# A change to a kernel

A Trainium2 kernel in raw Bass. Each change is traced through the code before it is run; then its result is given, and at the end why.

## The inputs

From the reference program:

~~~python
D_MODEL = 1024
BATCH = 1
SEQ = 256
DEPTH = 2
HEAD_DIM = 64
ROT_DIM = HEAD_DIM // 4
ROPE_THETA = 500000.0
EPS = 1e-6
Q_BLOCK = 128
A_HEADS = 4
IDX_HEADS = 8
IDX_DIM = 64
INDEX_TOPK = 256
B_HEADS = 4
MOBA_BLOCK = 256
MOBA_TOPK = 3
MOBA_Q_CHUNK = 16
C_HEADS = 4
C_VDIM = 2 * HEAD_DIM
D_FF = 2816
WIDTH_A = A_HEADS * HEAD_DIM
WIDTH_B = B_HEADS * HEAD_DIM
WIDTH_C = C_HEADS * C_VDIM
MIX_WIDTH = WIDTH_A + WIDTH_B + WIDTH_C
IN_SPLITS = (A_HEADS * HEAD_DIM, HEAD_DIM, HEAD_DIM, IDX_HEADS * IDX_DIM, IDX_DIM, IDX_HEADS,
             B_HEADS * HEAD_DIM, B_HEADS * HEAD_DIM, B_HEADS * HEAD_DIM,
             C_HEADS * 2 * HEAD_DIM, C_HEADS * 2 * HEAD_DIM, C_HEADS * C_VDIM,
             D_MODEL, D_MODEL, D_MODEL)
IN_WIDTH = sum(IN_SPLITS)
GDN_HEADS = 8
GDN_DK = 128
GDN_DV = 128
GDN_CONV = 4
CHUNK = 64
CNV_CH = 1024
CNV_K = 31
W_Q = GDN_HEADS * GDN_DK
W_K = GDN_HEADS * GDN_DK
W_V = GDN_HEADS * GDN_DV
W_Z = GDN_HEADS * GDN_DV
W_BETA = GDN_HEADS
def setup_inputs(seed=0):
    out = dict(first_inputs(seed))
    for name, value in second_inputs(seed + 1).items():
        if name != "x":
            out[name + "_2"] = value
    return out
def setup_inputs(seed=0):
    import zlib
    import numpy as np
    out = dict(_drawn_inputs(seed))
    spreads = {}
    factors = {'ffn1_norm_pre_2': 3.247,
     'ffn1_norm_post_2': 4.784,
     'mix_norm_post_2': 3.25,
     'gdn_norm_w_2': 11.846,
     'cnv_pw1_b_2': 4.087,
     'cnv_ln_g_2': 9.733,
     'cnv_ln_b_2': 4.214,
     'ffn2_norm_pre_2': 4.865,
     'ffn2_norm_post_2': 20.233,
     'cnv_b_o_2': 7.399}
    for name, (base, spread) in spreads.items():
        noise = np.random.default_rng([zlib.crc32(name.encode()), seed]).standard_normal(out[name].shape)
        drawn = base * np.exp(spread * noise) if base else spread * noise
        out[name] = __import__('jax').numpy.asarray(drawn.astype(out[name].dtype))
    for name, factor in factors.items():
        out[name] = (out[name] * factor).astype(out[name].dtype)
    return out
~~~

## The kernel

This version passes the check below. Parts that the changes do not touch are left out, as marked.

~~~python
import math
from contextlib import ExitStack
import numpy as np
import concourse.bass as bass
from concourse import mybir
F32 = mybir.dt.float32
F32R = mybir.dt.float32r
I32 = mybir.dt.int32
ALU = mybir.AluOpType
ACT = mybir.ActivationFunctionType
AX = mybir.AxisListType
P = 128
D = 1024
KB = D // P
S = 256
QT = S // P
# ... lines 17 to 24 left out
HD = 64
# ... lines 26 to 38 left out
QA, KA, VA, QI, KI, WI = 0, 256, 320, 384, 896, 960
QB, KBC, VB, QC, KC, VC, GATES = 968, 1224, 1480, 1736, 2248, 2760, 3272
# ... lines 41 to 51 left out
MIX1_TILES = [("VC", VC, 512), ("SA", QA, 456), ("QI", QI, 512), ("VB", VB, 256), ("BB", QB, 512), ("QC", QC, 512),
              ("KC", KC, 512)]
N_PROJ = len(MIX1_TILES)
MIX1_TILES += [("GATE", GATES + 256 * i, 256) for i in range(12)]
SA_FRONT, SA_BACK = 384, 72
PART_WIDTHS = {FFN_TILES + 4 * i + m: 2 * n for i, (_, _, n) in enumerate(MIX1_TILES[:N_PROJ]) for m in range(4) if n < 512}
LAST_PARTS = {n: FFN_TILES + 4 * i + 3 for i, (n, _, _) in enumerate(MIX1_TILES[:N_PROJ]) if n[0] != "V"}
# ... lines 59 to 65 stand in the diff
MIX2_TILES = ([(f"GLU_{n}{i}", c + 512 * i, 512) for i in range(2) for n, c in (("G", M_GLU + D), ("A", M_GLU))]
              + [(f"QKV{i}", M_QKV + 512 * i, 512) for i in range(6)]
              + [(f"GATE{i}", M_GATES + 512 * i, 512) for i in range(4)]
              + [(f"Z{i}", M_Z + 512 * i, 512) for i in range(2)])
FILL = [n for n, _, _ in MIX2_TILES if n[0] in "GZ" and n[:3] != "GLU"]
UNITS = [(g, q) for g in ("B", "C0", "C1", "A") for q in range(QT)]
INDEX_HEADS = [(0, (0, 2, 4, 6)), (0, (1, 3, 5, 7)), (1, (0, 2)), (1, (1, 3)), (1, (4, 6)), (1, (5, 7))]
class Track:
    def __init__(self, sem, plan, name, env, once=False):
        self.sem, self.names, self.env, self.count, self.once = sem, [], env, 0, once
        self.plan = plan.setdefault(name, [])
    def did(self, event):
        if event not in self.names:
            self.names.append(event)
        assert not self.plan or self.plan[self.count % len(self.plan)] == event, event
        self.count += 1
        return 1
    def at(self, event, lay=None):
        if event not in self.plan:
            self.env.missing.append((self, event))
            return 1
        lay = 0 if self.once else self.env.lay if lay is None else lay
        return lay * len(self.plan) + self.plan.index(event) + 1
# ... lines 89 to 110 left out
def program(nc, a, out, plan):
    env = Env()
    counted = bool(plan)
    env.lay, env.missing = 0, []
    tracks = {}
    with ExitStack() as ctx:
        def sb(name, shape, dt=F32):
            return ctx.enter_context(nc.sbuf_tensor(name, [P] + shape, dt))[:]
        def sem(name):
            return ctx.enter_context(nc.semaphore(name))
# ... lines 121 to 129 left out
        sq = sb("sq", [KB, S])
# ... lines 131 to 160 left out
        PS = ctx.enter_context(nc.psum_tensor("PS", [P, 8, 512], F32))
# ... lines 162 to 190 left out
        def bank(b, at=0, to=512):
            return PS[:, b, at:to]
# ... lines 193 to 203 left out
        def view(width):
            at = off[0]
            off[0] += width
            assert off[0] <= WIDE, off[0]
            return W[:, at:at + width]
# ... lines 209 to 289 left out
        def load_post(sp, s, lay, key):
            sp.wait_ge(x_upd, 4 * s + 4)
            sp.dma_start(post, a[key][lay].unsqueeze(0).to_broadcast([P, D])).then_inc(post_in, 16)
# ... lines 293 to 295 left out
        def load_step(sp, t, w, name, c, n):
            if name == "SA":
                for m in range(4):
                    dst = slot(t.slot())[:, 0:2 * n].rearrange("p (k n) -> p k n", k=2)
                    ks = slice(2 * m, 2 * m + 2)
                    load_parts(sp, t, [(dst[:, :, 0:SA_FRONT], w[:, ks, QA:QA + SA_FRONT]),
                                       (dst[:, :, SA_FRONT:n], w[:, ks, KI:KI + SA_BACK])])
            elif name == "VB":
# ... lines 304 to 310 left out
        def _(sp):
# ... lines 312 to 346 left out
                sp.wait_ge(x_upd, 4 * 3 * LAYERS * BLOCKS + (1 + b))
                sp.dma_start(ov[:, q, h], x[:, q, h]).then_inc(out_done, 16)
            sp.wait_ge(out_done, 16 * 4)
        off[0] = 0
        ybuf = view(2 * QT * 512).rearrange("p (i t n) -> p i t n", i=2, t=QT)
        va = view(QT * HD).rearrange("p (t n) -> p t n", t=QT)
# ... lines 353 to 359 stand in the diff
        ibias = [view(P), view(S)]
        smb = view(2 * 1024).rearrange("p (i n) -> p i n", i=2)
        ptb = view(2 * 1024).rearrange("p (i n) -> p i n", i=2)
        nmax = view(8).rearrange("p (i n) -> p i n", i=2)
# ... lines 364 to 370 stand in the diff
        off[0] = 0
        conv = view(KB * S).rearrange("p (k s) -> p k s", k=KB)
        ab = view(2 * S).rearrange("p (i s) -> p i s", i=2)
        lg = view(4 * S).rearrange("p (i s) -> p i s", i=4)
        gtok = view(QT * 8).rearrange("p (t h) -> p t h", t=QT)
        ngtok = view(QT * 8).rearrange("p (t h) -> p t h", t=QT)
# ... lines 377 to 399 left out
        acc = lambda m, b0=0: bank(b0 + m // 2, (m % 2) * S, (m % 2 + 1) * S)
        pair = lambda b: PS[:, b, :].rearrange("p (i s) -> p i s", i=2)
# ... lines 402 to 413 left out
        def high(e, t, n=1):
            for _ in range(n):
                s_ = t.slot()
                e.wait_ge(landed[s_], t.landed())
                e.wait_ge(used, t.number() + 1)
                dst, src = part_views(t, wh)
                act_(dst, src, ACT.Copy).then_inc(hi_ready, 1)
                t.k += 1
        def low(e, t, n=1, engine=None):
            for _ in range(n):
# ... lines 424 to 451 left out
        def by_head(ap):
            return ap.rearrange("p t (h d) -> p t h d", d=HD)
        mm = nc.tensor.matmul
        act_ = nc.scalar.activation
        v_ = nc.vector
# ... lines 457 to 543 left out
        def pe_ffn(pe, t, ff, s, tag, first_at, by_half=False, between=lambda: None, down_at=None, inner=lambda: None):
# ... lines 545 to 593 left out
            def ready(c):
# ... lines 595 to 598 left out
                if down_at is not None:
                    down_at(c)
            pe_down_tok(pe, t, FB, hblk, ready, (ff[0], tag + ".dn"), by_half, between, inner)
        def pe_mix1(pe, t, tr, so, s, lay):
            def values(name, n, q, m, i, frees):
                for kk in range(2):
# ... lines 605 to 608 left out
                    one, ins = three(bank(BANK_OF[name] + q, 0, n), xblk(k, q * P, (q + 1) * P), w, k == 0, k == KB - 1)
# ... lines 610 to 613 left out
            def gate(between=lambda: None):
# ... lines 615 to 625 left out
                                             (m, j, k2) == (0, 0, 0), (m, k2) == (1, 3))
                            if j == 0 and k2 == 0:
                                one.then_inc(used, 1)
                    t.k += 1
                    if m == 0:
                        between()
# ... lines 632 to 638 stand in the diff
                    for q in range(QT):
                        o = i % 2 * S + q * P
                        ins = nc.tensor.transpose(bank(4 + i // 2, o, o + P), ybuf[:, c % 2, q, i * P:(i + 1) * P], ident[:])
                ins.then_inc(tr[0].sem, tr[0].did("t." + name))
            def index(j):
# ... lines 644 to 650 stand in the diff
                    for p_, h in enumerate(pair_):
                        r = slice(p_ * HD, (p_ + 1) * HD)
                        ins = mm(bank(6 + p_, i_ * nk, (i_ + 1) * nk),
                                 heads[r, 2 + h // 2, q * P:(q + 1) * P], heads[r, 0, 0:nk], start=True, stop=True)
                ins.then_inc(tr[0].sem, tr[0].did(f"index{j + 1}"))
            def after(name, m):
                if (name, m) == ("QI", 2):
                    turn("SA")
                elif (name, m) == ("VB", 2):
                    turn("QI")
                elif (name, m) == ("BB", 0):
                    index(0)
                elif (name, m) == ("QC", 0):
                    index(2)
                elif (name, m) == ("QC", 2):
                    turn("BB")
                elif (name, m) == ("KC", 0):
                    index(4)
                elif (name, m) == ("KC", 2):
                    turn("QC")
            def free(name):
# ... lines 672 to 678 stand in the diff
                elif name == "QC":
                    pe.wait_ge(tr[1].sem, tr[1].at("cp.VB"))
                elif name == "KC":
                    pe.wait_ge(tr[2].sem, tr[2].at("y.BB"))
            for name, _, width in MIX1_TILES[:N_PROJ]:
                if name == "VC":
# ... lines 685 to 699 left out
                        if m < 3:
                            after(name, m)
                ins.then_inc(tr[0].sem, tr[0].did("p." + name))
            gate()
            maps = {"A": [(6 + i, 1, c) for c in range(2) for i in range(2)],
                    "B": [(8 + i, 10 + i, c) for c in range(2) for i in range(2)],
# ... lines 706 to 712 stand in the diff
                    if j == 1:
                        pe.wait_ge(tr[1].sem, tr[1].at("hd.KC"))
                    if j >= 2:
                        pe.wait_ge(so[2].sem, so[2].at(f"sm{j - 1}"))
                    nk = P * (q + 1)
                    for m in (0, 2, 1, 3):
                        qb, kb, half = maps[gr][m]
                        r = slice(half * HD, (half + 1) * HD)
                        o = (m % 2) * nk
                        ins = mm(bank((6 if j == 0 else 4) + half, o, o + nk), heads[r, qb, q * P:(q + 1) * P],
                                 heads[r, kb, 0:nk], start=True, stop=True)
                    ins.then_inc(so[0].sem, so[0].did(f"s{j}"))
                if j == 0:
                    gate(lambda: turn("KC"))
# ... lines 727 to 747 left out
                if j >= 2:
# ... lines 749 to 758 left out
                    for m, kb in order:
                        if gr == "A":
                            v, r, blk = va[:, kb, :], slice((m // 2) * HD, (m // 2 + 1) * HD), m % 2
                        elif gr == "B":
# ... lines 763 to 801 left out
        def pe_beta_decay(pe, s):
            pe.wait_ge(m2[2].sem, m2[2].at("ba.l"))
            for k in range(KB):
                pe.wait_ge(xl_made, part_of(s, 1, k))
                w = [z[:, k].rearrange("p i n -> p (i n)") for z in (ba_h, ba_l)]
                _, ins = three(PS[0:40, 4, 0:S], w, xblk(k), k == 0, k == KB - 1)
# ... lines 808 to 820 left out
        def pe_mix2(pe, t, s):
# ... lines 822 to 855 left out
            for n in range(2, 6):
                pe.wait_ge(m2[1].sem, m2[1].at(f"cp.QKV{n - 2}"))
# ... lines 858 to 862 left out
            pe_down(pe, t, 0, 8, lambda k: (oh[:, k, :], ol[:, k, :]), ready_a, (m2[0], "ya"),
                    lambda: pe.wait_ge(m2[1].sem, m2[1].at("cp.Z1")))
# ... lines 865 to 873 left out
        def pe_delta(pe, t):
# ... lines 875 to 878 left out
            def fill():
                name, m = FILL[fills[0] // 4], fills[0] % 4
                fills[0] += 1
                if m == 0:
                    prev = "QKV5" if name == FILL[0] else FILL[FILL.index(name) - 1]
                    pe.wait_ge(m2[1].sem, m2[1].at("cp." + prev))
# ... lines 885 to 894 left out
            for g in range(2):
                q_, k_, v_h = (lambda h, c, o_=o_: heads[:, o_ + 4 * g + h, c * P:(c + 1) * P] for o_ in (0, 8, 16))
                for c in range(QT):
# ... lines 898 to 905 left out
                    elif c == 0:
                        pe.wait_ge(m2[1].sem, m2[1].at("cp.QKV4"))
# ... lines 908 to 1008 left out
            pe.wait_ge(cv[2].sem, cv[2].at("sq.all"))
# ... lines 1010 to 1046 left out
        def _(pe):
# ... lines 1048 to 1071 left out
        def act_rstd(e, tr, tag, src, scale, eps, n, i=0, ready=None, name=None):
            r_ = rstd[:, i, 0:n]
            act_(r_, src, ACT.Ln, bias=consts[:, eps:eps + 1], scale=scale).then_inc(
                tr[1].sem, tr[1].did(f"{tag}.ln"))
            e.wait_ge(tr[1].sem, tr[1].at(f"{tag}.ln"))
            act_(r_, r_, ACT.Exp, scale=-0.5).then_inc(
                tr[1].sem, tr[1].did(f"{tag}.rstd"))
        def act_parts(e, tr, dst, src, made, name):
            for b in range(4):
                e.wait_ge(*made(b))
                act_(blk2(dst, b), blk2(src, b), ACT.Copy).then_inc(tr[1].sem, tr[1].did(f"{name}{b}"))
        def act_xh(e, s, q, ks, gain):
            for k in ks:
                e.wait_ge(xt_done, 8 * s + 4 * q + k // 2 + 1)
                act_(xh[:, k, q * P:(q + 1) * P], xt_bank(s, q, k), ACT.Identity, scale=gain(k)).then_inc(xh_made, 1)
        def act_sum(e, tr, name, col, src, spare, scale):
            act_(spare, src, ACT.Square, scale=scale, accum_out=ss[:, col:col + 1]).then_inc(tr[1].sem, tr[1].did(name))
        def act_root(e, tr, lay, made, tag, col, n=1, bias=None):
# ... lines 1090 to 1098 left out
        def act_post(e, tr, lay, tag, q, made, scale=1.0):
# ... lines 1100 to 1105 left out
        def act_post_by_half(e, tr, lay, tag, made):
# ... lines 1107 to 1118 left out
            act_(r_, r_, ACT.Exp, scale=-0.5, bias=consts[:, 2:3]).then_inc(tr[1].sem, tr[1].did(f"{tag}.1.rstd"))
        def act_mix_in(e, t, tr, s, gain, post=None):
# ... lines 1121 to 1136 left out
            else:
# ... lines 1138 to 1144 left out
                for b in (2, 3):
                    act_(tok(sqt, b), tok(x, b), ACT.Copy, scale=rs[:, 1:2]).then_inc(xn_made, 1)
            act_xh(e, s, 1, range(KB), gain)
        def act_ffn(e, t, ff, tr, s, tag, gain, post=None, midway=lambda: None, more=1, chunk=lambda c: None):
            if s == 0:
# ... lines 1150 to 1158 left out
                act_(small[:], bank(3, 0, SMALL), ACT.Copy).then_inc(pro_act.sem, pro_act.did("small"))
# ... lines 1160 to 1180 left out
            def silu(c):
                for q in range(QT):
# ... lines 1183 to 1187 left out
                    act_(act2[:, c % 2, q, :], bank(GU_BANKS[c % 3][q], 0, CHUNK), ACT.Silu, scale=rs[:, q:q + 1]).then_inc(
                        ff[1].sem, ff[1].did(f"{tag}.g{c}.{q}"))
            def turned(c):
                e.wait_ge(ff[0].sem, ff[0].at(f"{tag}.ht{c}"))
                act_(hh[:, 2 * c * S:(2 * c + 2) * S], bank(4 + c % 2), ACT.Copy).then_inc(
# ... lines 1193 to 1204 left out
        def act_mix1(e, t, tr, so):
            def made(name):
                e.wait_ge(tr[0].sem, tr[0].at("p." + name))
                return PS[:, BANK_OF[name]:BANK_OF[name] + 2, :]
            def square(name):
                n = NORMED[name]
                act_(sqh(TURNED.index(name) % 2, n), made(name)[:, :, 0:n], ACT.Square).then_inc(
                    tr[1].sem, tr[1].did("sq." + name))
            def root(name):
                n = QT * NORMED[name] // HD
                c = TURNED.index(name) % 2
                e.wait_ge(tr[2].sem, tr[2].at("ss." + name))
                act_rstd(e, tr, name, head_ss[:, c, 0:n], 1.0 / HD, 0, n, c)
            def take(name):
                e.wait_ge(tr[0].sem, tr[0].at("t." + name))
                at = 0
                for to, n, r in HEADS_OUT[name]:
                    src = PS[:, 4:6, :].rearrange("p b n -> p (b n)")[:, at:at + n * S]
                    dst = heads[:, to:to + n, :].rearrange("p b s -> p (b s)")
                    if r is None:
                        ins = act_(dst, src, ACT.Copy)
                    else:
                        ins = act_(dst, src, ACT.Identity, scale=small[:, 6 * env.lay + r:6 * env.lay + r + 1])
                    at += n * S
                ins.then_inc(tr[1].sem, tr[1].did("hd." + name))
# ... lines 1230 to 1256 stand in the diff
            high(e, t, 2)
            relu(0)
            relu(1)
            high(e, t, 2)
            square("BB")
            for name, before, j in (("QC", "BB", 2), ("KC", "QC", 4)):
# ... lines 1263 to 1265 left out
                relu(j)
                relu(j + 1)
# ... lines 1268 to 1272 left out
            root("KC")
            high(e, t, 1)
            g = [0]
            def gate(parts=2):
# ... lines 1277 to 1280 left out
                act_(hidb(2 * k, 2), bank(2 + k % 2), ACT.Tanh, scale=0.5).then_inc(so[1].sem, so[1].did(f"gate{k}"))
            gate(0)
            for j in range(len(UNITS) + 2):
                if j < len(UNITS):
                    nk = P * (UNITS[j][1] + 1)
                    high(e, t, 2)
                    e.wait_ge(so[2].sem, so[2].at(f"nm{j}"))
                    for m in range(4):
                        z = smb[:, j % 2, m * nk:(m + 1) * nk]
                        ins = act_(z, z, ACT.Exp, bias=nmax[:, j % 2, m:m + 1], accum_out=rsum[:, j % 2, m:m + 1])
                    ins.then_inc(so[1].sem, so[1].did(f"e{j}"))
                if j == 0:
                    take("KC")
                gate(0 if j < len(UNITS) else 2)
                if 1 <= j <= len(UNITS):
# ... lines 1296 to 1299 left out
                    src = PS[:, 6:8, :].rearrange("p b n -> p (b n)")
                    act_(ptb[:, u % 2, 0:n], src[:, 0:n], ACT.Copy).then_inc(so[1].sem, so[1].did(f"pt{u}"))
                if j >= 2:
# ... lines 1303 to 1306 left out
                    act_(oT1[:, b0:b0 + 2, q * P:(q + 1) * P], pair((u // 2) % 2)[:, :, q * P:(q + 1) * P],
                         ACT.Copy).then_inc(so[1].sem, so[1].did(f"o{u}"))
# ... lines 1309 to 1312 left out
                    if gr == "B" and q == 1:
                        e.wait_ge(so[1].sem, so[1].at(f"o{u}"))
                        act_(blk2(oh, 1), blk2(oT1, 1), ACT.Copy).then_inc(so[1].sem, so[1].did("oh1"))
# ... lines 1316 to 1318 left out
            act_(blk2(oh, 0), blk2(oT1, 0), ACT.Copy).then_inc(so[1].sem, so[1].did("oh0"))
# ... lines 1320 to 1325 left out
            for i in range(2):
                e.wait_ge(so[2].sem, so[2].at(f"nc{i}"))
                act_(blk2(oh, 2 + i), blk2(oT1, 2 + i), ACT.Copy).then_inc(so[1].sem, so[1].did(f"oh{2 + i}"))
            high(e, t, 4)
            for b in range(4):
                e.wait_ge(tr[2].sem, tr[2].at(f"mc{b}"))
                act_(blk2(xh, b), bank(4 + b), ACT.Copy).then_inc(tr[1].sem, tr[1].did(f"mh{b}"))
# ... lines 1333 to 1336 left out
        def act_ba():
# ... lines 1338 to 1340 left out
            act_(ba_h[:, :, 4, :], ba_raw[:, :, 1, :], ACT.Copy).then_inc(m2[1].sem, m2[1].did("ba.h"))
        def act_mix2(e, t):
# ... lines 1343 to 1346 left out
            def square(n):
# ... lines 1348 to 1350 left out
                act_(sq[:, n % 2 * 4:n % 2 * 4 + 4, :], heads[:, 4 * n:4 * n + 4, :], ACT.Square).then_inc(
# ... lines 1352 to 1370 left out
            act_(ab[0:8, 1, :], PS[0:8, 4, 0:S], ACT.Tanh, scale=0.5).then_inc(m2[1].sem, m2[1].did("cp.BETA"))
            high(e, t, 3)
            e.wait_ge(m2[2].sem, m2[2].at("absa"))
            act_(lg[AROWS, 1, :], lg[AROWS, 0, :], ACT.Exp, scale=-1.0).then_inc(m2[1].sem, m2[1].did("sp.e"))
# ... lines 1375 to 1381 left out
            act_(gtok, bank(4, 0, 16).rearrange("p (t h) -> p t h", t=QT), ACT.Copy).then_inc(m2[1].sem, m2[1].did("gtok"))
            act_(ngtok, bank(4, 0, 16).rearrange("p (t h) -> p t h", t=QT), ACT.Copy, scale=-1.0).then_inc(m2[1].sem, m2[1].did("ngtok"))
            act_(bgtok, bank(4, 0, 16).rearrange("p (t h) -> p t h", t=QT), ACT.Exp).then_inc(m2[1].sem, m2[1].did("egtok"))
            act_(btok, bank(5, 0, 16).rearrange("p (t h) -> p t h", t=QT), ACT.Copy).then_inc(m2[1].sem, m2[1].did("btok"))
            high(e, t, 3)
            tables(SILU_TANH)
            for n in range(6):
# ... lines 1389 to 1406 left out
                act_(qpad[:, n % 2, :, CTAPS - 1:], both_banks((n + 1) % 2 * 2).rearrange("p (b s) -> p b s", b=4), ACT.Copy).then_inc(
                    m2[1].sem, m2[1].did(f"cp.QKV{n}"))
            act_delta(e, t, lambda: silu(5))
        def act_delta(e, t, last_silu):
# ... lines 1411 to 1415 left out
            def copy(dst, b, n):
                act_(dst, four(b), ACT.Copy).then_inc(dl[1].sem, dl[1].did(n))
            def fill(read_first=False):
# ... lines 1419 to 1422 left out
                if m == 3:
# ... lines 1424 to 1429 left out
                    ins.then_inc(m2[1].sem, m2[1].did("cp." + name))
# ... lines 1431 to 1441 left out
            for g in range(2):
# ... lines 1443 to 1451 left out
                for c in range(QT):
                    wp(f"{g}.tr0.{c}")
                    act_(Tc[c], bank(3 + 2 * c, 0, S).rearrange("p (h n) -> p h n", h=4), ACT.Copy).then_inc(
# ... lines 1455 to 1458 left out
                for l in range(1, 6):
                    for c in range(QT):
                        wp(f"{g}.m{l}.{c}")
                        act_(m1n[c], blocks(2 + 2 * c, 32), ACT.Copy).then_inc(dl[1].sem, dl[1].did(f"{g}.mc{l}.{c}"))
                        if l > 1:
                            wp(f"{g}.tr{l - 1}.{c}")
                            act_(Uc[c], blocks(3 + 2 * c, HD), ACT.Copy).then_inc(dl[1].sem, dl[1].did(f"{g}.U{l - 1}.{c}"))
                    if l <= 3 - g:
                        fill()
                for c in range(QT):
                    wp(f"{g}.m6.{c}")
                    act_(m1[c][half[1]], blocks(2 + 2 * c, HD)[half[1]], ACT.Copy).then_inc(
# ... lines 1471 to 1482 left out
                if g == 1:
                    e.wait_ge(cv[0].sem, cv[0].at("mean.sum"))
                    act_(bank(6, 0, S), bank(6, 0, S), ACT.Copy, scale=1.0 / D).then_inc(cv[1].sem, cv[1].did("mean"))
# ... lines 1486 to 1489 left out
                if g == 1:
                    for k in range(4):
                        e.wait_ge(cv[2].sem, cv[2].at(f"cent{k}"))
                        act_(lnsq[k], blk2(conv, k), ACT.Square).then_inc(cv[1].sem, cv[1].did(f"ln.sq{k}"))
# ... lines 1494 to 1501 left out
            def root(i):
                e.wait_ge(dl[0].sem, dl[0].at(f"os{i}"))
                z = bank(NORM_BANKS[i])
                act_(z, z, ACT.Ln, bias=consts[:, 0:1], scale=1.0 / P).then_inc(dl[1].sem, dl[1].did(f"o{i}.ln"))
                e.wait_ge(dl[1].sem, dl[1].at(f"o{i}.ln"))
                act_(z, z, ACT.Exp, scale=-0.5).then_inc(dl[1].sem, dl[1].did(f"o{i}.rstd"))
            def part(b):
                e.wait_ge(dl[2].sem, dl[2].at(f"oz{b}"))
                act_(blk2(oh, b), bank(NORM_BANKS[b]), ACT.Copy).then_inc(dl[1].sem, dl[1].did(f"oh{b}"))
# ... lines 1511 to 1514 left out
            act_(r_, r_, ACT.Ln, bias=consts[:, 1:2], scale=1.0 / D).then_inc(cv[1].sem, cv[1].did("ln.ln"))
# ... lines 1516 to 1520 left out
            act_(r_, r_, ACT.Exp, scale=-0.5).then_inc(cv[1].sem, cv[1].did("ln.rstd"))
# ... lines 1522 to 1528 left out
            for k in range(KB):
# ... lines 1530 to 1538 left out
                if k % 2 == 1:
                    e.wait_ge(cv[1].sem, cv[1].at(f"cvs{k}"))
                    act_(blk2(xh, b), bank(CONV_BANKS[b]), ACT.Copy).then_inc(cv[1].sem, cv[1].did(f"ch{b}"))
# ... lines 1542 to 1544 left out
            for k in range(KB):
                bo = env.g2[:, k, B_O:B_O + 1]
                act_(sq[:, k, :], hidb(KB + k), ACT.Identity, scale=bo, bias=bo).then_inc(m2[1].sem, m2[1].did(f"bo{k}"))
# ... lines 1548 to 1550 left out
            for b in range(4):
                e.wait_ge(m2[2].sem, m2[2].at(f"mb{b}"))
                act_(blk2(xh, b), bank(4 + b), ACT.Copy).then_inc(m2[1].sem, m2[1].did(f"mh{b}"))
# ... lines 1554 to 1556 left out
        def _(e):
# ... lines 1558 to 1560 left out
            act_(cols1[:], bank(1, 0, KB * ROWS1).rearrange("p (k r) -> p k r", k=KB), ACT.Copy).then_inc(
# ... lines 1562 to 1574 left out
            def cols2_made():
                for b in range(2):
                    e.wait_ge(pro_pe.sem, pro_pe.at(f"cols2.{b}"))
                    act_(cols2[:, 4 * b:4 * b + 4, :], bank(6 + b, 0, 4 * ROWS2).rearrange("p (k r) -> p k r", k=4),
                         ACT.Copy).then_inc(pro_act.sem, pro_act.did(f"cols2.{b}" if b == 0 else "cols2.1b"))
                act_(small2[:], bank(6, 4 * ROWS2, 4 * ROWS2 + LAYERS), ACT.Copy).then_inc(
# ... lines 1581 to 1618 left out
        def step(e, tr, ins, name):
            ins.then_inc(tr[2].sem, tr[2].did(name))
            e.wait_ge(tr[2].sem, tr[2].at(name))
# ... lines 1622 to 1631 left out
        def dve_parts(e, tr, dst, src, highs, made, name, blocks=range(4)):
# ... lines 1633 to 1639 left out
        def dve_post(e, tr, tag, loaded, lay, by_half=False):
            def gained(q):
# ... lines 1642 to 1647 left out
            def added(q):
                e.wait_ge(tr[1].sem, tr[1].at(f"{tag}.{q}.rstd", lay))
                for b in (2 * q, 2 * q + 1):
                    e.wait_ge(tr[2].sem, tr[2].at(f"{tag}.s{b}", lay))
                    v_.scalar_tensor_tensor(tok(x, b), bank(b), rs[:, 2 + q:3 + q], tok(x, b), ALU.mult,
                                            ALU.add).then_inc(x_upd, 1)
            return gained, added
        def dve_residual(e, track_, made, lay):
            def added(q):
                for b in (2 * q, 2 * q + 1):
                    e.wait_ge(track_.sem, track_.at(f"{made}.{b}", lay))
                    v_.scalar_tensor_tensor(tok(x, b), bank(b), 0.5, tok(x, b), ALU.mult, ALU.add).then_inc(x_upd, 1)
            return (lambda q: None), added
        def dve_mix_in(e, tr, s, gain, update):
            gained, added = update
# ... lines 1663 to 1680 left out
        def dve_ffn(e, t, ff, tr, s, tag, gain, update=None, midway=lambda: None, chunk=lambda c: None):
            gained, added = update or (lambda q: None, lambda q: None)
            if s == 0:
                low(e, t, 1)
            gained(0)
# ... lines 1686 to 1689 left out
            if s < 3 * LAYERS + 1:
                gained(1)
# ... lines 1692 to 1702 left out
            if s > 3 * LAYERS:
                gained(1)
# ... lines 1705 to 1724 left out
                    low(e, t, 2)
            low(e, t, 8)
            midway()
            low(e, t, FB - AHEAD - 2 - 8)
        def dve_index(e, tr, j):
            q, hs = INDEX_HEADS[j]
# ... lines 1731 to 1737 stand in the diff
                else:
                    ins = v_.scalar_tensor_tensor(isc[q], src, wi[:, q, h:h + 1], isc[q], ALU.mult, ALU.add)
                step(e, tr, ins, name)
            if j in (1, 5):
                v_.tensor_tensor(isc[q], isc[q], cmask[:, S - nk:S], ALU.add).then_inc(tr[2].sem, tr[2].did(f"isc{q}"))
                hold(e, "vector", tr[2].sem, tr[2].at(f"isc{q}"))
        def dve_topk(e, tr, q, r):
# ... lines 1745 to 1751 left out
            if r == TOPK // 8 - 1:
                nk = P * (q + 1)
                step(e, tr, v_.tensor_tensor(ibias[q], work[q], isc[q], ALU.not_equal), f"kept{q}")
                step(e, tr, v_.tensor_scalar(ibias[q], ibias[q], 1.0, -NEG, ALU.subtract, ALU.mult), f"bias{q}")
                step(e, tr, v_.tensor_tensor(ibias[q], ibias[q], cmask[:, S - nk:S], ALU.add), f"ibias{q}")
        def dve_mix1(e, t, tr, so, lay):
# ... lines 1758 to 1760 left out
            def squares(name):
                n, c = NORMED[name], TURNED.index(name) % 2
                e.wait_ge(tr[1].sem, tr[1].at("sq." + name))
                v_.tensor_reduce(head_ss[:, c, 0:QT * n // HD], sqh(c, n).rearrange("p t (h d) -> p (t h) d", d=HD), AX.X,
                                 ALU.add).then_inc(tr[2].sem, tr[2].did("ss." + name))
            def normed(name):
                n, i = NORMED[name], TURNED.index(name)
                c, nh = i % 2, n // HD
                b = BANK_OF[name]
                e.wait_ge(tr[1].sem, tr[1].at(name + ".rstd"))
                if i >= 2:
                    e.wait_ge(tr[0].sem, tr[0].at("t." + TURNED[i - 2]))
                r_ = rstd[:, c, 0:QT * nh].rearrange("p (t h) -> p t h", t=QT)
                w_ = 256 if name == "SA" else n
                ins = v_.tensor_tensor(by_head(ybuf[:, c, :, 0:w_]), by_head(PS[:, b:b + 2, 0:w_]),
                                       r_[:, :, 0:w_ // HD].unsqueeze(3).to_broadcast([P, QT, w_ // HD, HD]), ALU.mult)
                if name == "SA":
                    ins = v_.tensor_tensor(by_head(ybuf[:, c, :, 256:384]),
# ... lines 1779 to 1804 stand in the diff
            dve_index(e, tr, 1)
            for i, name in enumerate(("BB", "QC")):
# ... lines 1807 to 1820 stand in the diff
                z = smb[:, j % 2, 0:4 * nk].rearrange("p (m n) -> p m n", m=4)
                mask = ibias[q] if gr == "A" else cmask[:, S - nk:S]
                for c in range(2):
                    src = bank((6 if j == 0 else 4) + c, 0, 2 * nk).rearrange("p (i n) -> p i n", i=2)
                    ins = v_.scalar_tensor_tensor(z[:, 2 * c:2 * c + 2, :], src, HD ** -0.5, bc(mask, 2), ALU.mult, ALU.add)
                    if c == 0:
                        ins.then_inc(so[2].sem, so[2].did(f"sm{j}.0"))
                step(e, so, ins, f"sm{j}")
# ... lines 1829 to 1832 left out
                elif j < 6:
# ... lines 1834 to 1837 left out
                step(e, so, v_.reciprocal(ri, rsum[:, j % 2, :]), f"ri{j}")
                if gr[0] == "C":
                    second_maps = ri[:, 2:4]
                    step(e, so, v_.tensor_scalar(second_maps, second_maps, lam[:, lay:lay + 1], None, ALU.mult), f"rl{j}")
                    step(e, so, v_.tensor_tensor(z, z, bcl(ri, nk), ALU.mult), f"pp{j}")
                    ins = v_.tensor_tensor(z[:, 0:2, :], z[:, 0:2, :], z[:, 2:4, :], ALU.subtract)
                else:
                    ins = v_.tensor_tensor(z, z, bcl(ri, nk), ALU.mult)
# ... lines 1846 to 1857 left out
            for b in range(4):
                e.wait_ge(tr[0].sem, tr[0].at(f"yb.{b}"))
                v_.scalar_tensor_tensor(blk2(merged, b), hidb(8 + 2 * b, 2), 1.0, bank(4 + b), ALU.add, ALU.mult).then_inc(
                    tr[2].sem, tr[2].did(f"mb{b}"))
            dve_parts(e, so, ol, oT1, oh, "oh", "ol", (2, 3))
            def gate(n, h0, b0, b):
                e.wait_ge(tr[0].sem, tr[0].at(f"y{n}.{b}"))
                step(e, tr, v_.scalar_tensor_tensor(bank(b0 + b), hidb(h0 + 2 * b, 2), 1.0, bank(b0 + b), ALU.add, ALU.mult),
                     f"g{n}{b}")
            for b in range(4):
                gate("a", 0, 0, b)
                v_.tensor_tensor(blk2(merged, b), blk2(merged, b), bank(b), ALU.add).then_inc(tr[2].sem, tr[2].did(f"ma{b}"))
            for b in range(4):
# ... lines 1871 to 1874 left out
                v_.tensor_tensor(bank(4 + b), bank(4 + b), blk2(merged, b), ALU.add).then_inc(tr[2].sem, tr[2].did(f"mc{b}"))
# ... lines 1876 to 1889 left out
        def dve_angles(e, c):
# ... lines 1891 to 1910 left out
            elif c == 6:
# ... lines 1912 to 1914 left out
                v_.tensor_reduce(lsum.rearrange("p (l a) -> p l a", l=LAYERS), lp, AX.X, ALU.add).then_inc(
                    pro_dve.sem, pro_dve.did("lsum"))
        def dve_lambda(e):
# ... lines 1918 to 1927 left out
            e.wait_ge(pro_act.sem, pro_act.at("cos"))
# ... lines 1929 to 1960 left out
        def dve_mix2(e, lay):
# ... lines 1962 to 1974 left out
            def short(n, b0s=(0, 2)):
                e.wait_ge(m2[1].sem, m2[1].at(f"cp.QKV{n}"))
# ... lines 1977 to 2001 left out
            e.wait_ge(m2[1].sem, m2[1].at("cp.BETA"))
# ... lines 2003 to 2028 left out
            def normed(i):
                e.wait_ge(dl[1].sem, dl[1].at(f"o{i}.rstd"))
                z = bank(NORM_BANKS[i])
                v_.scalar_tensor_tensor(z, blk2(oT2, i), env.h2[:, 0:1], z, ALU.mult, ALU.mult).then_inc(dl[2].sem, dl[2].did(f"on{i}"))
            def zgated(i):
                e.wait_ge(m2[1].sem, m2[1].at(f"cp.Z{i // 2}"))
# ... lines 2035 to 2077 left out
        def dve_delta(e, taps):
# ... lines 2079 to 2083 left out
            for g in range(2):
# ... lines 2085 to 2121 left out
                for l in range(1, 7):
                    if (g, l) == (1, 6):
                        for i in range(4):
                            e.wait_ge(cv[2].sem, cv[2].at(f"cv.0.{TAPS - 1}.{i}"))
                        v_.tensor_tensor(lnsq[2], blk2(conv, 0), blk2(conv, 1), ALU.add).then_inc(cv[2].sem, cv[2].did("mean.0"))
                        e.wait_ge(cv[2].sem, cv[2].at("mean.0"))
                        v_.tensor_tensor(lnsq[2][:, 0:S], lnsq[2][:, 0:S], lnsq[2][:, S:2 * S], ALU.add).then_inc(
# ... lines 2129 to 2143 left out
                else:
                    e.wait_ge(cv[2].sem, cv[2].at(f"cv.1.{TAPS - 1}.3"))
                    v_.tensor_tensor(lnsq[3], blk2(conv, 2), blk2(conv, 3), ALU.add).then_inc(cv[2].sem, cv[2].did("mean.all"))
# ... lines 2147 to 2153 left out
            for i in (0, 2):
                e.wait_ge(cv[1].sem, cv[1].at(f"ln.sq{i + 1}"))
                v_.tensor_tensor(lnsq[i], lnsq[i], lnsq[i + 1], ALU.add).then_inc(cv[2].sem, cv[2].did(f"sq.{i}"))
            e.wait_ge(cv[2].sem, cv[2].at("sq.2"))
            v_.tensor_tensor(lnsq[0], lnsq[0], lnsq[2], ALU.add).then_inc(cv[2].sem, cv[2].did("sq.all"))
        @block.vector
        def _(e):
# ... lines 2161 to 2231 left out
        def _(e):
# ... lines 2233 to 2281 left out
def kernel(**inputs):
# ... lines 2283 to 2291 left out
    _, plan = build({})
    nc, _ = build(plan)
    r = run_bass_kernel_spmd(nc, [{f"in_{k}_dram": v for k, v in arrays.items()}], core_ids=[0])
    return r.results[0]["out_0_dram"]
~~~

## The check

Each version is built for the chip and then run in the instruction-level simulator with its race detector on. The run must end, and the outputs must be finite and agree with the reference within bounds. A version can fail by a data race, a semaphore race, a deadlock, NaN or inf, wrong values, a read of memory that it has not written, or a refusal by the build. The simulator fills memory that was never written with NaN and refuses most reads of bytes that still belong to an earlier tile.

## Change 1, to the kernel above

~~~diff
--- before.py
+++ after.py
@@ -59,7 +59,7 @@
 BANK_OF = {"VC": 0, "SA": 2, "QI": 0, "VB": 2, "BB": 0, "QC": 2, "KC": 0}
 TURNED = ("SA", "QI", "BB", "QC", "KC")
 NORMED = {"SA": 320, "BB": 512, "QC": 512, "KC": 512}
-HEAD_TYPES = {"SA": ((0, 4, 0), (4, 6, 1), (6, 8, None)), "QI": ((0, 8, None),), "BB": ((0, 4, 2), (4, 8, 3)),
+HEAD_TYPES = {"SA": ((0, 4, 0), (4, 5, 1), (6, 7, None)), "QI": ((0, 8, None),), "BB": ((0, 4, 2), (4, 8, 3)),
               "QC": ((0, 8, 4),), "KC": ((0, 8, 5),)}
 HEADS_OUT = {"SA": ((6, 2, 0), (1, 1, 1), (0, 1, None)), "QI": ((2, 4, None),), "BB": ((8, 2, 2), (10, 2, 3)),
              "QC": ((12, 4, 4),), "KC": ((16, 4, 5),)}
@@ -353,7 +353,6 @@
         wi = view(QT * 8).rearrange("p (t n) -> p t n", t=QT)
         vb = view(QT * 256).rearrange("p (t n) -> p t n", t=QT)
         vc = view(QT * 512).rearrange("p (t n) -> p t n", t=QT)
-        rl = view(2 * 512).rearrange("p (i n) -> p i n", i=2)
         isc = [view(P), view(S)]
         work = [view(P), view(S)]
         top8 = view(8)
@@ -364,7 +363,7 @@
         rsum = view(8).rearrange("p (i n) -> p i n", i=2)
         rinv = view(8).rearrange("p (i n) -> p i n", i=2)
         oT1 = view(KB * S).rearrange("p (k s) -> p k s", k=KB)
-        by_cos, by_sin = (view(QT * 8 * 16).rearrange("p (t h d) -> p t h d", t=QT, h=8) for _ in range(2))
+        by_sin = view(QT * 8 * 16).rearrange("p (t h d) -> p t h d", t=QT, h=8)
         head_ss = view(2 * 16).rearrange("p (i n) -> p i n", i=2)
         cos0, sin0 = (view(QT * 16).rearrange("p (t d) -> p t d", t=QT) for _ in range(2))
         cosg, sing = (view(6 * LAYERS * QT * 16).rearrange("p (r t d) -> p r t d", r=6 * LAYERS, t=QT) for _ in range(2))
@@ -632,7 +631,10 @@
                 ins.then_inc(so[0].sem, so[0].did(f"gate{k}"))
             def turn(name):
                 c = TURNED.index(name)
-                pe.wait_ge(tr[2].sem, tr[2].at("h." + name))
+                if name != "QI":
+                    pe.wait_ge(tr[2].sem, tr[2].at("y." + name))
+                if name in ("SA", "QI"):
+                    pe.wait_ge(tr[1].sem, tr[1].at("cp.KI" if name == "SA" else "cp.QI"))
                 if c:
                     pe.wait_ge(tr[1].sem, tr[1].at("hd." + TURNED[c - 1]))
                 for i in range(4):
@@ -644,7 +646,7 @@
                 if j == 0:
                     pe.wait_ge(tr[1].sem, tr[1].at("hd.QI"))
                 else:
-                    pe.wait_ge(tr[1].sem, tr[1].at(f"relu{j - 1}"))
+                    pe.wait_ge(tr[2].sem, tr[2].at(f"acc{j - 1}"))
                 (q, even), (_, odd) = INDEX_HEADS[j:j + 2]
                 nk = P * (q + 1)
                 for i_, pair_ in enumerate(zip(even, odd)):
@@ -672,7 +674,7 @@
                 if name == "QI":
                     pe.wait_ge(tr[1].sem, tr[1].at("cp.VC"))
                 elif name == "VB":
-                    pe.wait_ge(tr[1].sem, tr[1].at("cp.WI"))
+                    pe.wait_ge(tr[1].sem, tr[1].at("cp.KI"))
                     pe.wait_ge(tr[2].sem, tr[2].at("y.SA"))
                 elif name == "BB":
                     pe.wait_ge(tr[1].sem, tr[1].at("cp.QI"))
@@ -706,7 +708,7 @@
                     "C0": [(12 + i, 16 + i, c) for c in range(2) for i in range(2)],
                     "C1": [(14 + i, 18 + i, c) for c in range(2) for i in range(2)]}
             pe.wait_ge(tr[1].sem, tr[1].at("hd.BB"))
-            pe.wait_ge(tr[1].sem, tr[1].at("relu5"))
+            pe.wait_ge(tr[2].sem, tr[2].at("acc5"))
             for j in range(len(UNITS) + 2):
                 if j < len(UNITS):
                     gr, q = UNITS[j]
@@ -1230,27 +1232,28 @@
             def relu(j):
                 if j % 2 == 0:
                     e.wait_ge(tr[0].sem, tr[0].at(f"index{j + 1}"))
-                if j >= 2:
-                    e.wait_ge(tr[2].sem, tr[2].at(f"acc{j - 2}"))
-                act_(rl[:, j % 2, :], bank(6 + j % 2), ACT.Relu).then_inc(tr[1].sem, tr[1].did(f"relu{j}"))
+                act_(bank(6 + j % 2), bank(6 + j % 2), ACT.Relu).then_inc(tr[1].sem, tr[1].did(f"relu{j}"))
             e.wait_ge(pro_dve.sem, pro_dve.at("head_gains"))
             high(e, t, 2)
             act_(vc, made("VC"), ACT.Copy).then_inc(tr[1].sem, tr[1].did("cp.VC"))
             high(e, t, 5)
             square("SA")
             sa = made("SA")
+            act_(va, sa[:, :, 320:384], ACT.Copy).then_inc(tr[1].sem, tr[1].did("cp.VA"))
+            act_(wi, sa[:, :, 448:456], ACT.Copy, scale=float((8 * 64) ** -0.5)).then_inc(tr[1].sem, tr[1].did("cp.WI"))
+            high(e, t, 1)
+            e.wait_ge(tr[2].sem, tr[2].at("r.SA"))
             act_(ybuf[:, 0, :, 384:512].rearrange("p t (i d) -> p t i d", i=2),
                  sa[:, :, 384:448].unsqueeze(2).to_broadcast([P, QT, 2, HD]), ACT.Copy).then_inc(
                 tr[1].sem, tr[1].did("cp.KI"))
-            act_(va, sa[:, :, 320:384], ACT.Copy).then_inc(tr[1].sem, tr[1].did("cp.VA"))
-            act_(wi, sa[:, :, 448:456], ACT.Copy, scale=float((8 * 64) ** -0.5)).then_inc(tr[1].sem, tr[1].did("cp.WI"))
-            high(e, t, 1)
             root("SA")
             high(e, t, 2)
             take("SA")
             high(e, t, 1)
+            high(e, t, 1)
+            e.wait_ge(tr[2].sem, tr[2].at("r.QI"))
             act_(ybuf[:, 1], made("QI"), ACT.Copy).then_inc(tr[1].sem, tr[1].did("cp.QI"))
-            high(e, t, 3)
+            high(e, t, 2)
             take("QI")
             high(e, t, 1)
             act_(vb, made("VB")[:, :, 0:256], ACT.Copy).then_inc(tr[1].sem, tr[1].did("cp.VB"))
@@ -1731,7 +1734,7 @@
             nk = P * (q + 1)
             e.wait_ge(tr[1].sem, tr[1].at(f"relu{j}"))
             for i, h in enumerate(hs):
-                src = rl[:, j % 2, i * nk:(i + 1) * nk]
+                src = bank(6 + j % 2, i * nk, (i + 1) * nk)
                 name = f"acc{j}" if h == hs[-1] else f"acc{j}.{h}"
                 if h == 0:
                     ins = v_.tensor_scalar(isc[q], src, wi[:, q, 0:1], None, ALU.mult)
@@ -1779,26 +1782,41 @@
                                            PS[:, b:b + 2, 256:320].unsqueeze(2).to_broadcast([P, QT, 2, HD]),
                                            r_[:, :, 4:5].unsqueeze(3).to_broadcast([P, QT, 2, HD]), ALU.mult)
                 step(e, tr, ins, "y." + name)
+            def heads_of(name):
+                b = BANK_OF[name]
+                return by_head(PS[:, b:b + 2, :] if name != "SA" else PS[:, b:b + 2, 0:448])
+            def table(gained, zero, r, n):
+                tab = zero if r is None else gained[:, 6 * lay + r]
+                return tab.unsqueeze(2).to_broadcast([P, QT, n, 16])
+            def sines(name):
+                if name == "QI":
+                    e.wait_ge(tr[0].sem, tr[0].at("p.QI"))
+                else:
+                    e.wait_ge(tr[1].sem, tr[1].at("cp.WI" if name == "SA" else "sq." + name))
+                y = heads_of(name)
+                for h0, h1, r in HEAD_TYPES[name]:
+                    tab = table(sing, sin0, r, h1 - h0)
+                    for to, at in ((0, 8), (8, 0)):
+                        ins = v_.tensor_tensor(by_sin[:, :, h0:h1, to:to + 8], y[:, :, h0:h1, at:at + 8], tab[:, :, :, at:at + 8],
+                                               ALU.mult)
+                step(e, tr, ins, "sin." + name)
             def rotated(name):
-                if name == "SA":
-                    e.wait_ge(tr[1].sem, tr[1].at("cp.KI"))
-                elif name == "QI":
-                    e.wait_ge(tr[1].sem, tr[1].at("cp.QI"))
-                y = by_head(ybuf[:, TURNED.index(name) % 2])
-                for to, zero, gained in ((by_cos, cos0, cosg), (by_sin, sin0, sing)):
-                    for h0, h1, r in HEAD_TYPES[name]:
-                        tab = zero if r is None else gained[:, 6 * lay + r]
-                        ins = v_.tensor_tensor(to[:, :, h0:h1, :], y[:, :, h0:h1, 0:16],
-                                               tab.unsqueeze(2).to_broadcast([P, QT, h1 - h0, 16]), ALU.mult)
+                y = heads_of(name)
+                for h0, h1, r in HEAD_TYPES[name]:
+                    z = y[:, :, h0:h1, 0:16]
+                    ins = v_.tensor_tensor(z, z, table(cosg, cos0, r, h1 - h0), ALU.mult)
+                step(e, tr, ins, "cos." + name)
+                for h0, h1 in ((0, 5), (6, 7)) if name == "SA" else ((0, 8),):
+                    z = y[:, :, h0:h1, 0:16]
+                    ins = v_.tensor_tensor(z, z, by_sin[:, :, h0:h1, :], ALU.add)
                 step(e, tr, ins, "r." + name)
-                v_.tensor_tensor(y[:, :, :, 0:8], by_cos[:, :, :, 0:8], by_sin[:, :, :, 8:16], ALU.add)
-                v_.tensor_tensor(y[:, :, :, 8:16], by_cos[:, :, :, 8:16], by_sin[:, :, :, 0:8], ALU.add).then_inc(
-                    tr[2].sem, tr[2].did("h." + name))
             last_low("SA")
             squares("SA")
+            sines("SA")
+            rotated("SA")
+            normed("SA")
             last_low("QI")
-            normed("SA")
-            rotated("SA")
+            sines("QI")
             rotated("QI")
             last_low("BB")
             dve_index(e, tr, 0)
@@ -1807,14 +1825,16 @@
                 for r in (2 * i, 2 * i + 1):
                     dve_topk(e, tr, 0, r)
                 squares(name)
+                sines(name)
+                rotated(name)
+                normed(name)
                 last_low("QC" if name == "BB" else "KC")
-                normed(name)
-                rotated(name)
                 dve_index(e, tr, 2 + 2 * i)
                 dve_index(e, tr, 3 + 2 * i)
             squares("KC")
+            sines("KC")
+            rotated("KC")
             normed("KC")
-            rotated("KC")
             for j, (gr, q) in enumerate(UNITS):
                 nk = P * (q + 1)
                 e.wait_ge(so[0].sem, so[0].at(f"s{j}"))
~~~

### Trace

1. Hunks in order.
 - `HEAD_TYPES["SA"]` shrinks to one K head and one KI head.
 - Views `rl` (1024 columns) and `by_cos` (256) leave W.
 - `turn` waits on `y.` and/or `cp.KI`/`cp.QI` instead of `h.`.
 - `index` waits `acc{j-1}`, not `relu{j-1}`.
 - `free("VB")` waits `cp.KI`, not `cp.WI`.
 - The score loop waits `acc5`, not `relu5`.
 - `relu` runs in place on banks 6/7.
 - ACT takes VA and WI first, then waits `r.SA` before `cp.KI` and `r.QI` before `cp.QI`; one `high` moves earlier.
 - `dve_index` reads banks 6/7.
 - The rotation runs in place on PSUM, before `normed`.

2. SA columns. `heads_of("SA")` is `PS[:, 2:4, 0:448]`, seven heads of 64: 0-3 are Q, 4 is K (256:320), 5 is VA (320:384), 6 is KI (384:448). WI sits at 448:456, outside. `HEAD_TYPES` gives 0:4, 4:5, 6:7, so `by_sin` head 5 stays unwritten. Is it read? The adds use `((0, 5), (6, 7))`, so head 5 is skipped and VA is untouched.

3. Arithmetic. Old: out[0:8] = y[0:8]cos[0:8] + y[8:16]sin[8:16], and out[8:16] = y[8:16]cos[8:16] + y[0:8]sin[0:8]. New pairs `((0, 8), (8, 0))`: `by_sin[0:8] = y[8:16]*tab[8:16]` and `by_sin[8:16] = y[0:8]*tab[0:8]`; cos then scales y in place and `by_sin` is added. The results are identical. The rstd factor is one per token and head, so it commutes with the rotation, and `normed` applies it afterwards. KI and QI had no norm before. Does the in-place change spoil the sum of squares? `squares` waits `sq.`, which ACT took from raw PSUM; the first PSUM write comes after `step(..., "sin.")`, later still. Good.

4. SA bank conflicts, banks 2 and 3. ACT order: `sq.SA`, `cp.VA`, `cp.WI`, `high`, wait `r.SA`, `cp.KI`, `root`. DVE `sines("SA")` waits `cp.WI`, a count on `tr[1]` that covers every earlier ACT increment, so ACT's reads are over. ACT returns only after `r.SA`. DVE's next touch is `normed("SA")`, which waits `SA.rstd`; that count lies above `cp.KI`, so the two never overlap in the bank. The Trainium skill's PSUM page says two engines in one bank and quadrant collide even read against read; the counts keep them apart. VB's matmuls into 2 and 3 wait both `cp.KI` and `y.SA`.

5. QI, banks 0 and 1. DVE waits `p.QI`, rotates, and signals `r.QI`; ACT then copies to `ybuf[:, 1]`. BB's matmuls wait `cp.QI`, which follows `r.QI`. For BB, `sines` waits `sq.BB`; ACT's next printed PSUM work is elsewhere, and KC waits `y.BB`, DVE's last read. QC in 2/3 is read until `y.QC`; `turn("QC")` waits for that before the gates write bank 2 or 3. KC is released by `turn("KC")` in the j = 0 gate, which waits `y.KC`. These close.

6. `turn`. SA waits `y.SA` and `cp.KI`, covering `ybuf[:,0]` columns 0:384 and 384:512. QI waits `cp.QI`, which fills all of `ybuf[:,1]`. Others wait `y.`. Slot reuse: `normed` for i >= 2 still waits `t.` of i-2.

7. Index chain. `index(0)` writes banks 6 and 7; relu0 rewrites bank 6, relu1 bank 7. `dve_index(0)` reads bank 6 after relu0, while ACT may be in bank 7: different banks. `index(2)` waits `acc1`, a `tr[2]` count above `acc0`. relu2 waits `index3`, which follows `acc1`, so the dropped `acc{j-2}` wait is implied. `index(4)` waits `acc3`. The first scores go to banks 6 and 7 after `acc5`. Extents: q=0 has 4 heads x 128 = 512; q=1 has 2 x 256 = 512. Each relu therefore rewrites only written columns.

8. Operand legality. DVE reads one PSUM tensor plus an SBUF table and writes fp32 PSUM; the skill permits 4-byte PSUM writes and one PSUM tensor input. ACT Relu PSUM to PSUM in fp32 is legal as well.

9. Same-engine order on DVE. The sine products are read by the add; `step` on `sin.` and `cos.` waits the last instruction's increment, and a drain stands between instructions. The next `sines` overwrites `by_sin` only after `step("r.")`. The table is read-only.

10. Deadlock for SA. The ACT chain is `cp.WI`, one `high`, wait `r.SA`. DVE reaches `r.SA` needing only `p.SA`, `sq.SA`, `cp.WI`. `normed("SA")` now precedes `last_low("QI")`. Could that `high` need a part whose low half comes later? ACT must have converted at least two parts before `act_mix1`, since only two precede `made("VC")`, which needs four. With exactly two, this `high` converts part 9, and its `used` wait reaches back by the depth of the high buffers. With depth two or more it asks for SA's part 7 or earlier, whose low is in `last_low("SA")`. The depth is in lines left out.

11. Deadlock for QI. With exactly two parts before `act_mix1`, as in step 10, ACT has now made 14 parts before `r.QI` instead of 13; QI needs 12. Part 13 at depth two needs part 11 used: QI's last, whose low is in `last_low("QI")`, ahead of `sines("QI")`. PE at (QI, 2) needs `y.SA` and `cp.KI`, both earlier. High counts: 1+3 became 1+1+2, so the total holds.

12. Deadlock for BB. `normed("BB")` now comes before `last_low("QC")` and needs `BB.rstd`. ACT's `root("BB")` needs `ss.BB`, already issued; what stands beside it in lines 1263-1265 is left out. `acc1` is signalled before `squares("BB")`, so PE passes `index(2)`. `y.BB` for `turn("BB")` needs nothing later from PE.

13. W layout. Every view after `vc` moves down 1024 columns, those after `by_cos` 1280; `cos0` moves from 12624 to 11344. Could the second set of views, starting again at 0, overwrite the live tables? Its total is left out. The condition `s < 3 * LAYERS + 1` suggests the first block's layers finish before the second block, when the tables are dead. Whether prologue scratch overlaps the moved tables is not printed.

14. Weighing. No printed access is left unordered, values match, and each removed wait is replaced or implied by another, except DVE's on `cp.KI` and `cp.QI`, which the rotation no longer needs because it no longer reads `ybuf`. The riskiest new access is ACT's `cp.KI` read of banks 2/3 beside DVE's in-place rotation, closed by `tr[2].at("r.SA")` on one side and `SA.rstd` on the other. Residual risk is a stall from reordered low parts, or the moved views. The forecast is a pass.

Verdict before the run: it passes the check (chance of passing: 77 in 100).

### Result

The version passed the check. It also gave the right result on a Trainium2 chip.

## Why change 1 passed

A near version failed with a data race:

~~~text
PsumBankConflict: PSUM bank conflict (core 0): Activation READ(PS) and the earlier DVE READ(PS) both use PSUM bank 2, partitions 0-31, and nothing orders them: the earlier instruction is DVE instruction #181 and engine Activation is only synchronized with DVE instructions through #175.
Prior Instruction I-25339 : DVE TensorTensor out=[dt.float32@W_set+11160:[[14820, 128], [128, 2], [1, 8]]] in=[dt.float32@PS_set+1408:[[4096, 128], [512, 2], [1, 8]], dt.float32@W_set+11376:[[14820, 128], [16, 2], [1, 8]]] op=AluOpType.mult  update:S[first_mix_vector]++1
[cut]
~~~

From that version to this one:

~~~diff
--- before.py
+++ after.py
@@ -1790,5 +1790,8 @@
                 return tab.unsqueeze(2).to_broadcast([P, QT, n, 16])
             def sines(name):
-                e.wait_ge(tr[0].sem, tr[0].at("p." + name))
+                if name == "QI":
+                    e.wait_ge(tr[0].sem, tr[0].at("p.QI"))
+                else:
+                    e.wait_ge(tr[1].sem, tr[1].at("cp.WI" if name == "SA" else "sq." + name))
                 y = heads_of(name)
                 for h0, h1, r in HEAD_TYPES[name]:
@@ -1797,5 +1800,5 @@
                         ins = v_.tensor_tensor(by_sin[:, :, h0:h1, to:to + 8], y[:, :, h0:h1, at:at + 8], tab[:, :, :, at:at + 8],
                                                ALU.mult)
-                ins.then_inc(tr[2].sem, tr[2].did("sin." + name))
+                step(e, tr, ins, "sin." + name)
             def rotated(name):
                 y = heads_of(name)
@@ -1809,6 +1812,6 @@
                 step(e, tr, ins, "r." + name)
             last_low("SA")
+            squares("SA")
             sines("SA")
-            squares("SA")
             rotated("SA")
             normed("SA")
@@ -1822,6 +1825,6 @@
                 for r in (2 * i, 2 * i + 1):
                     dve_topk(e, tr, 0, r)
+                squares(name)
                 sines(name)
-                squares(name)
                 rotated(name)
                 normed(name)
@@ -1829,6 +1832,6 @@
                 dve_index(e, tr, 2 + 2 * i)
                 dve_index(e, tr, 3 + 2 * i)
+            squares("KC")
             sines("KC")
-            squares("KC")
             rotated("KC")
             normed("KC")
~~~

The easiest break is SA in banks 2 and 3: ACT still reads them for `square("SA")`, `cp.VA` and `cp.WI` when DVE starts rotating there. In `sines`, `e.wait_ge(tr[1].sem, tr[1].at("cp.WI" if name == "SA" else "sq." + name))` keeps them apart. That ACT count covers all three reads, and ACT returns to the bank only after `r.SA`.

The near version waited only on `p.`, which orders DVE after the matmuls but not against ACT. Its message names DVE #181, a read at PS offset 1408: bank 2 starts at 1024, so this is column 384, the KI head, with the table at offset 0. That is the last of the six SA `sines` instructions (three head groups, two halves). ACT was synchronized with DVE only through #175, the one before those six. The ACT instruction is cut from the message; likely it is the square or one of the VA and WI copies.

The rule is in the message and on the PSUM page: two engines may not use one bank and quadrant unordered, reads against reads included. Here the passing version also ran right on the chip; no chip run of the near version is shown.

The trace in hindsight. The forecast was right. Step 4 decided it: it found the `cp.WI` count, the return after `r.SA`, and the read-against-read rule that the near version broke.

W positions recount: 12624 - 1280 = 11344 for `cos0`, so `sin0` is 11376, the operand in the message. Step 9's "a drain stands between instructions" closes nothing: the VectorE page says the drain does not make a same-engine read-after-write safe. The `step` waits close it.

Steps 10, 11, 12 and 13 rested on left-out lines: the depth of the high parts, lines beside `root("BB")`, the second set of views and the prologue scratch. The pass settles those doubts for this run: no deadlock and no overwritten table.

To carry over. When in-place work moves one engine onto a PSUM bank that another engine still reads, check that its wait covers that engine's last read of the bank before the handover, not just the matmul that filled it, since two reads also conflict.
